# A change to a kernel

A Trainium2 kernel in Tile. Each change is traced through the code before it is run; then its result is given, and at the end why.

## The inputs

From the reference program:

~~~python
D_MODEL = 1024
BATCH = 1
SEQ = 256
DEPTH = 2
GRID_W = 64
CTX_LEN = 256
HEAD_DIM = 64
A_HEADS = 4
A_KV_HEADS = 2
A_BLOCK = 128
A_WINDOW = 128
ROPE_BASE = 10000.0
SSD_HEADS = 8
SSD_HEAD_DIM = 64
SSD_INNER = SSD_HEADS * SSD_HEAD_DIM
SSD_GROUPS = 2
SSD_STATE = 64
SSD_CONV = 5
SSD_CHUNK = 128
SSD_CONV_DIM = SSD_INNER + 2 * SSD_GROUPS * SSD_STATE
NA_HEADS = 4
NA_WIN_ROWS = 8
NA_WIN_COLS = 16
A_WIDTH = A_HEADS * HEAD_DIM
NA_WIDTH = NA_HEADS * HEAD_DIM
D_MIX = A_WIDTH + SSD_INNER + NA_WIDTH
A_IN = (A_HEADS + 2 * A_KV_HEADS) * HEAD_DIM
SSD_IN = SSD_INNER + SSD_CONV_DIM + 2 * SSD_HEADS
NA_IN = 3 * NA_WIDTH
N_IN = A_IN + SSD_IN + NA_IN
MOE_GROUPS = 4
MOE_EXPERTS = 8
MOE_TOPK = 2
D_EXPERT = 256
N_MOD = 6
RMS_EPS = 1e-6
NEG_INF = -1e30
kernel_name = 'hybrid_parallel_heads_diffusion_trunk'
F32 = jnp.float32
~~~

The reference program's inputs, by name, type and shape:

~~~text
x: float32 [1, 256, 1024]
c: float32 [1, 1024]
ctx: float32 [1, 256, 1024]
c_ctx: float32 [1024]
w_mod: float32 [2, 1024, 6144]
b_mod: float32 [2, 6144]
g_mix: float32 [2, 1024]
w_in: float32 [2, 1024, 2576]
attn_sink: float32 [2, 4]
ssd_conv_w: float32 [2, 5, 768]
ssd_conv_b: float32 [2, 768]
ssd_dt_bias: float32 [2, 2, 8]
ssd_a_log: float32 [2, 2, 8]
ssd_d: float32 [2, 8]
ssd_norm_g: float32 [2, 512]
na_rpb: float32 [2, 4, 15, 31]
w_out: float32 [2, 1024, 1024]
g_ffn: float32 [2, 1024]
w_router_group: float32 [2, 1024, 4]
b_router_group: float32 [2, 4]
w_router_expert: float32 [2, 1024, 32]
b_router_expert: float32 [2, 32]
w_exp_gate: float32 [2, 4, 8, 1024, 256]
w_exp_up: float32 [2, 4, 8, 1024, 256]
w_exp_down: float32 [2, 4, 8, 256, 1024]
g_final: float32 [1024]
~~~

## The kernel

This version passes the check below. Parts that the changes do not touch are left out, as marked.

~~~python
from contextlib import ExitStack
import concourse.bass as bass
import concourse.tile as tile
from concourse import mybir
from concourse._compat import with_exitstack
F32 = mybir.dt.float32
FR = mybir.dt.float32r
BF = mybir.dt.bfloat16
I32 = mybir.dt.int32
AF = mybir.ActivationFunctionType
ALU = mybir.AluOpType
AX = mybir.AxisListType
PSUM = bass.MemoryType.PSUM
DRAM = bass.MemoryType.DRAM
P = 128
D = 1024
KD = 8
# ... lines 18 to 33 left out
def backbone(ctx: ExitStack, tc, I, out, dbg=None):
    nc = tc.nc
    V, S, G, T = nc.vector, nc.scalar, nc.gpsimd, nc.tensor
    def dump(name, ap):
        if dbg is not None and name in dbg:
            nc.scalar.dma_start(dbg[name], ap)
    per = ctx.enter_context(tc.tile_pool(name="per", bufs=1))
    ring = ctx.enter_context(tc.tile_pool(name="ring", bufs=1))
    o1 = ctx.enter_context(tc.tile_pool(name="o1", bufs=1))
    psum = ctx.enter_context(tc.tile_pool(name="psum", bufs=1, space=PSUM))
    dram = ctx.enter_context(tc.tile_pool(name="dram", bufs=1, space=DRAM))
    BANKS = {"mm": 2, "sp": 2, "tp": 1, "ys": 1, "sd": 1, "mod": 1}
    def ps(tag, shape=(P, 512)):
        return psum.tile(list(shape), F32, tag=tag, name=tag, bufs=BANKS[tag])
    RING = {"w": 3, "x4": 4, "sp": 2, "xn": 1, "m": 1}
    NRING2 = (4, 5)
    def slot(tag, dtype=F32):
        return ring.tile([P, 2048], dtype, tag=tag, name=tag, bufs=RING[tag])
    def unit(src, tag="w", line=None):
        n = src.shape[-1]
        t = slot(tag)
# ... lines 55 to 58 left out
    def bcast_row(tile_, src, eng=nc.scalar):
        eng.dma_start(tile_, bass.AP(tensor=src.tensor, offset=src.offset, ap=[[0, P]] + list(src.ap)[-1:]))
    class Line:
        def __init__(self):
            self.last = None
        def __call__(self, i_):
            if self.last is not None:
                tc.add_manual_dep(i_.ins, self.last.ins.name,
                                  mybir.DependencyInfo(mybir.DependencyClass.NoSync, mybir.DependencyReason.DATA),
                                  reason="order on an engine")
            self.last = i_
# ... lines 70 to 72 left out
    x01 = [per.tile([P, 2, D], F32, name=f"x{i}") for i in range(2)]
# ... lines 74 to 86 left out
    modrow = dram.tile([2, 2, 4, D], F32, name="modrow")
    h2d = dram.tile([512, D], F32, name="h2d")
    MD = {}
    def mod_setup(pool, first):
# ... lines 91 to 102 left out
        else:
            start_pool(G.memset(cc, 0.0))
# ... lines 105 to 107 left out
        MD.update(cc=cc, bm=bm, pool=pool, m=slot("m"))
    mcols = {}
    def mod_gen(l, q):
# ... lines 111 to 124 left out
        msb = MD["pool"].tile([P, 512], F32, tag="msb", name="msb", bufs=1)
# ... lines 126 to 149 left out
    def rstd_of(pool, ss, n, cnt, line=None, dve_line=None):
# ... lines 151 to 155 left out
        i_ = G.tensor_tensor(rs, ms, nhalf[:, 0:cnt], op=ALU.pow)
# ... lines 157 to 159 left out
    def eight(n, dtype=F32):
        m = 2048 // n
        ts = [o1.tile([P, m, n], dtype, tag=tag, name=tag) for tag in (("oA", "oB") if m == 4 else ("oA",))]
        def at(k, cols=slice(0, n), n_=None):
            return ts[k // m][:, k % m if n_ is None else slice(k % m, k % m + n_), cols]
        return at
    ncopy = [0]
    def pcopy(dst, src):
        ncopy[0] += 1
        if ncopy[0] % 2:
            S.copy(dst, src)
        else:
            V.tensor_copy(dst, src)
    def squares(t, hv, bank="sp"):
        S.activation(ps(bank), X[t][:, hv * 512:(hv + 1) * 512], AF.Square, accum_out=ssx[:, t, hv:hv + 1])
    def split(w, n, eng=V):
        wh, wl = (a[:, :n] for a in slot("sp", FR).rearrange("p (a n) -> a p n", a=2))
        S.copy(wh, w)
        eng.tensor_tensor(wl, w, wh.bitcast(F32), op=ALU.subtract)
        return wh, wl
    def wunit(l, u):
        if (l, u) in pre:
            return pre.pop((l, u))
        return unit(I["win"][l, u], line=load_line if l else None)
    pre = {}
    def mixers(l):
# ... lines 186 to 188 left out
        with ExitStack() as es:
            big = es.enter_context(tc.tile_pool(name=f"abig{l}", bufs=1))
            tp = es.enter_context(tc.tile_pool(name=f"atmp{l}", bufs=1))
            sm = es.enter_context(tc.tile_pool(name=f"asm{l}", bufs=6))
            def s2(shape, name):
                return tp.tile([P] + shape, F32, tag="s2", name=name, bufs=6)
            def t4(shape, name, dtype=F32):
                return tp.tile([P] + shape, dtype, tag="t4", name=name, bufs=4)
            def t2(shape, name):
                return tp.tile([P] + shape, F32, tag="t2", name=name, bufs=5)
# ... lines 199 to 201 left out
            def fetch_slab(m):
                if m in (0, 4, 7):
                    t = big.tile([P, 6, NTK], F32, tag="xc", name="xc").rearrange("p k n -> p (k n)")[:, 0:2048]
                else:
                    t = MD["m"] if m in (2, 6) else slot("w" if m == 3 else "xn")
                nc.sync.dma_start(t, I["wmod"][0, 0, m])
                slabs.append(t)
            if l == 0:
                fetch_slab(0)
                pre[0, 0] = slot("w")
# ... lines 212 to 220 left out
            masks = big.tile([P, 4 * P], FR, name="masks")
# ... lines 222 to 232 left out
            def tables():
                i_ = nc.sync.dma_start(cw, I["convw"][l])
                if l:
                    load_line(i_)
# ... lines 237 to 256 left out
            xh_, xl_ = ([slot("x4", FR).rearrange("p (k n) -> p k n", k=4) for _ in range(2)] for _ in range(2))
# ... lines 258 to 261 left out
            def modulate(k, n, s, x_, eng=V):
                seg = slice(s * 256, (s + 1) * 256)
                start_dve(V.tensor_copy(xh(k, seg, n), x_))
                eng.tensor_tensor(xl(k, seg, n), x_, xh(k, seg, n).bitcast(F32), op=ALU.subtract)
            def transposed(k2, s, xn):
                p = ps(("sp", "sp", "ys", "sd", "tp", "mod", "ys", "sd")[2 * k2 + s], (P, 2, 256))
                for kk in range(2):
                    for i in range(2):
                        k = k2 * 2 + kk
                        T.transpose(p[:, kk, i * P:(i + 1) * P], xn[i][:, k * P:(k + 1) * P], ident)
# ... lines 272 to 294 left out
            def part(i):
                parts.append([a.rearrange("p (k m) -> p k m", k=2) for a in
                              split(w01[i // 2][:, (i % 2) * 1024:(i % 2 + 1) * 1024], 1024, G)])
            def main(k, tiles):
                wh, wl = (a[:, k % 2] for a in parts[k // 2])
                for c in tiles:
                    cs = slice(c * P, (c + 1) * P)
                    start_pe(T.matmul(acc[c], wh[:, cs], xh(k)[:, 0], start=(k == 0), stop=False))
                    start_pe(T.matmul(acc[c], wh[:, cs], xl(k)[:, 0], start=False, stop=False))
                    start_pe(T.matmul(acc[c], wl[:, cs], xh(k)[:, 0], start=False, stop=(k == KD - 1)))
            if l == 0:
                acc = [ps("mm"), ps("mm"), ps("sp"), ps("sp")]
# ... lines 307 to 314 left out
                for t in range(4):
                    for hv in range(2):
                        squares(t, hv, "sp")
                s1 = sm.tile([P, 4], F32, tag="ss", name="s1")
                V.tensor_tensor(s1, ssx[:, :, 0], ssx[:, :, 1], op=ALU.add)
                rs = rstd_of(sm, s1, D, 4)
# ... lines 321 to 334 left out
                def columns(m, t):
# ... lines 336 to 343 left out
                    for s in range(2):
                        seg = slice(s * 256, (s + 1) * 256)
                        b_ = bc[:, m, s:s + 1]
# ... lines 347 to 349 left out
                        if s:
                            start_dve(V.tensor_scalar_add(h_, xf(m, seg), b_))
                        else:
                            start_act(S.activation(h_, xf(m, seg), AF.Identity, bias=b_))
                    for s in range(2):
                        seg = slice(s * 256, (s + 1) * 256)
                        start_dve(V.scalar_tensor_tensor(xl(m, seg)[:, 0], xf(m, seg), bc[:, m, s:s + 1],
                                                         xh(m, seg)[:, 0].bitcast(F32), op0=ALU.add,
                                                         op1=ALU.subtract))
# ... lines 359 to 363 left out
                rsb = t4([NTK], "rsb")
# ... lines 365 to 382 left out
                pre.update({(0, u): wunit(0, u) for u in (3, 4)})
                tl = Tiles([(2, 0), (2, 1)])
            else:
                acc = []
                tl = Tiles((u, i) for u in range(3) for i in range(2))
                xn = eight(D // 2)
                xn = [xn(2 * t, n_=2).rearrange("p k n -> p (k n)") for t in range(4)]
                s1 = sm.tile([P, 4], F32, tag="ss", name="s1")
                V.tensor_tensor(s1, ssx[:, :, 0], ssx[:, :, 1], op=ALU.add)
                rs = rstd_of(sm, s1, D, 4, start_pool)
                mod_setup(tp, False)
                start_pool(G.tensor_copy(identb, ident))
                for t in range(4):
                    if t == 2:
                        S.activation(xn[t], X[t], AF.Copy, scale=rs[:, t:t + 1])
                    else:
                        V.tensor_scalar_mul(xn[t], X[t], rs[:, t:t + 1])
                ac, bc = mcols[l, 0, "a"], mcols[l, 0, "b"]
                for k2 in range(4):
                    for s in range(2):
                        p = transposed(k2, s, xn[2 * s:2 * s + 2])
# ... lines 404 to 412 left out
                        modulate(2 * k2, 2, s, x_, V if s else G)
# ... lines 414 to 437 left out
            for ct in range(6):
# ... lines 439 to 443 left out
                G.memset(xp[:, :, 0:2], 0.0)
                G.memset(xp[:, :, 258:260], 0.0)
                S.copy(xp[:, :ns, 2:258], pv)
                yh = s2([2, 256], "yh")
                S.activation(yh[:, :ns], pv, AF.Identity, bias=cb[:, ct:ct + 1], scale=cw[:, ct, 2:3])
                for k in (0, 1, 3, 4):
                    V.scalar_tensor_tensor(yh[:, :ns], xp[:, :ns, k:k + 256], cw[:, ct, k:k + 1], yh[:, :ns],
                                           op0=ALU.mult, op1=ALU.add)
                th = s2([2, 256], "th")
                S.activation(th[:, :ns], yh[:, :ns], AF.Tanh)
                V.scalar_tensor_tensor(xc[:, ct, :n].rearrange("p (s n) -> p s n", s=ns), th[:, :ns], 1.0,
                                       yh[:, :ns], op0=ALU.add, op1=ALU.mult)
# ... lines 456 to 461 left out
            outs = [ps(b) for b in (("tp", "ys", "sd", "sp") if l == 0 else ("mm", "mm", "sp", "sp"))]
            wN(wn, 400, outs)
            for t, p in enumerate(outs):
                V.tensor_tensor(u0[:, t, :], p[:, 0:16], dtb, op=ALU.add)
                S.copy(vt[:, t, :], p[:, 16:400])
            mods(l, 4 if need_ctx else 0)
            ab = sm.tile([P, 4, 16], F32, tag="sp0", name="ab", bufs=1)
            ee = sm.tile([P, 4, 16], F32, tag="sp1", name="ee", bufs=1)
            e2 = sm.tile([P, 4, 16], F32, tag="sp2", name="e2", bufs=1)
            q = sm.tile([P, 4, 16], F32, tag="sp3", name="q", bufs=1)
            V.scalar_tensor_tensor(ab, u0, -1.0, u0, op0=ALU.mult, op1=ALU.max)
            S.activation(ee, ab, AF.Exp, scale=-1.0)
            V.tensor_scalar_add(ab, ee, 2.0)
            V.reciprocal(ab, ab)
            V.tensor_tensor(ee, ee, ab, op=ALU.mult)
# ... lines 477 to 481 left out
            V.tensor_scalar_max(ab, u0, 0.0)
            V.scalar_tensor_tensor(dt, q, 2.0, ab, op0=ALU.mult, op1=ALU.add)
            av = s2([4, 16], "av")
            V.tensor_tensor(av, dt, alg[:, None, :].to_broadcast([P, 4, 16]), op=ALU.mult)
            avh = big.tile([P, 4, 16], FR, name="avh")
            avl = big.tile([P, 4, 16], FR, name="avl")
            V.tensor_copy(avh, av)
            V.tensor_tensor(avl, av, avh.bitcast(F32), op=ALU.subtract)
# ... lines 490 to 501 left out
            xnat = slot("xn").rearrange("p (t n) -> p t n", t=4)
# ... lines 503 to 524 left out
            def advance(st0, t, d, st, name):
                o = big.tile([P, 4, 64], F32, name=name)
                V.tensor_tensor(o, st0, tot[:, t, d, :, None].to_broadcast([P, 4, 64]), op=ALU.mult)
                V.tensor_tensor(o, o, st, op=ALU.add)
# ... lines 529 to 540 left out
            def ssd_chunk(t):
                tok = slice(t * P, (t + 1) * P)
                M = {}
                for g in range(2):
                    for d, tri in ((0, triLE), (1, triGE)):
                        m_ = t4([2, 4, P], "M", FR)
                        for i, a_ in enumerate((avh, avl)):
                            (G if d and i else V).tensor_tensor(
                                m_[:, i], tri[:, None, :].to_broadcast([P, 4, P]),
                                a_[:, t, 8 * d + 4 * g:8 * d + 4 * g + 4, None].bitcast(F32).to_broadcast([P, 4, P]),
# ... lines 551 to 564 left out
                for g in range(2):
# ... lines 566 to 572 left out
                    W, W2 = (t2([4, P], "W") for _ in range(2))
                    G.tensor_tensor(W, triLE[:, None, :].to_broadcast([P, 4, P]),
                                    dt[:, t, 4 * g:4 * g + 4, None].to_broadcast([P, 4, P]), op=ALU.mult)
                    G.tensor_tensor(W2, triGE[:, None, :].to_broadcast([P, 4, P]),
                                    dt[:, t, 8 + 4 * g:8 + 4 * g + 4, None].to_broadcast([P, 4, P]), op=ALU.mult)
                    G.tensor_tensor(W, W, W2, op=ALU.add)
# ... lines 579 to 618 left out
            def z_post(y, p):
                silu_half(y, p, 512)
                return [oT(2, n_=4)]
            def q_post(y, p):
                S.activation(y, p, AF.Copy, scale=0.125)
                return [oT(0, n_=2), oT(6, n_=2)]
            def ssd_gate(s):
# ... lines 626 to 638 left out
                rn = rstd_of(sm, pn[:, 0:2], 512, 2)
# ... lines 640 to 652 left out
            def attn_pair(kT, seg, voff, oidx, sinks=None, wmask=False, bias=None):
# ... lines 654 to 656 left out
                PT = [t4([4, 256], "PT") for _ in range(2)]
                for qb in range(2):
                    q0 = seg * 256 + qb * P
                    sps = []
                    for hf in range(2):
                        r = slice(64 * hf, 64 * hf + 64)
                        sp = ps("sp")
                        sps.append(sp)
                        T.matmul(sp[:, :n], oT(oidx, slice(q0, q0 + P))[r], kT[r, k0 * P:k0 * P + n],
                                 start=True, stop=not wmask)
                    for hf in range(2):
                        sp = sps[hf]
                        if wmask:
                            o = (1 - qb) * P
                            T.matmul(sp[:, o:o + P], identb, mb[:, qb], start=False, stop=True)
                        if bias is not None:
                            V.tensor_tensor(sp[:, 0:256], sp[:, 0:256], bias[hf][:, qb, :], op=ALU.add)
                        mx = sm.tile([P, 1], F32, tag="mx", name="mx")
                        V.tensor_reduce(mx, sp[:, :n], axis=AX.X, op=ALU.max)
                        if sinks is not None:
# ... lines 677 to 680 left out
                        l_ = sm.tile([P, 1], F32, tag="l", name="l_")
                        S.activation(pr[:, :n], sp[:, :n], AF.Exp, bias=mx, accum_out=l_)
                        if sinks is not None:
                            es_ = sm.tile([P, 1], F32, tag="es", name="es_")
# ... lines 685 to 707 left out
            def attn_N(i):
                nb = []
                for hf in range(2):
                    b_ = t2([2, 256], "nb")
                    nc.scalar.dma_start(b_, I["nab"][l, 2 * i + hf])
                    nb.append(b_)
# ... lines 714 to 719 left out
            if need_ctx:
# ... lines 721 to 725 left out
                S.copy(kA, tile_())
# ... lines 727 to 731 left out
                S.copy(kN[:, 0], tile_())
# ... lines 733 to 736 left out
                S.copy(kN[:, 1], tile_())
# ... lines 738 to 743 left out
            else:
                tl = Tiles([(5, 0), (5, 1), (6, 0)])
                S.copy(kA, tl.next())
                rope(kA[:, 0:256])
                S.copy(kN[:, 0], tl.next())
                S.copy(kN[:, 1], tl.next())
# ... lines 750 to 764 left out
            for k in range(KD):
                dump(f"oT{l}{k}", oT(k))
        return oT
    def projection_and_experts(l, oT):
        nt = 4 if l == 0 else 2
        nj = 2 if l == 0 else 1
        with ExitStack() as es:
            big = es.enter_context(tc.tile_pool(name=f"bbig{l}", bufs=1))
            tmp = es.enter_context(tc.tile_pool(name=f"btmp{l}", bufs=1))
# ... lines 774 to 788 stand in the diff
            fetched, extra = {}, [0]
            fetch_line = Line()
            route_line = Line()
            def eunit(c, rest=False, eng=nc.sync, part=None, line=None):
                if c in fetched:
                    return fetched.pop(c)
                p_, i, e = c // 6, c % 6 // 2, c % 2
                src = I["wexp"][l, p_ + 16 * e, i]
                if rest:
                    tag = rest_turn[extra[0] % len(rest_turn)]
                    extra[0] += 1
# ... lines 800 to 807 stand in the diff
                if tag in RING:
                    t = slot(tag)
                elif tag == "x1":
# ... lines 811 to 816 stand in the diff
                    t = ring2.tile([P, 2048], F32, tag="w2", name="w2", bufs=R2)
                if part:
                    part.append((t, src))
                else:
                    ordered(line, eng.dma_start(t, src))
                return [t[:, h * D:(h + 1) * D] for h in range(2)]
            def prefetch(*cs, line=None):
                for c in cs:
                    fetched[c] = eunit(c, line=line)
            wo = [unit(I["wout"][l, i], "w" if i < 3 else "sp").rearrange("p (k n) -> p k n", k=4) for i in range(4)]
# ... lines 827 to 833 stand in the diff
            bcast_row(br, I["br"][l], nc.sync)
            iotk = big.tile([P, P], F32, name="iotk")
            bcast_row(iotk, I["iotk"], nc.sync)
# ... lines 837 to 852 stand in the diff
                for k in range(KD):
                    T.matmul(p[:, 0:36], mcols[l, 1, "b"][:, k, j:j + 1].to_broadcast([P, P]), wr[:, k, :],
                             start=(k == 0), stop=(k == KD - 1))
                l_ = big.tile([P, 36], F32, name=f"lb{j}")
                V.tensor_tensor(l_, p[:, 0:36], br, op=ALU.add)
                w_ = wr if j == nj - 1 else big.tile([P, KD, 36], F32, name=f"wra{j}")
                V.tensor_tensor(w_, wr, mcols[l, 1, "a"][:, :, j:j + 1].to_broadcast([P, KD, 36]), op=ALU.mult)
                wra.append(w_)
                lb.append(l_)
            def rtile(shape, name, dtype=F32):
                return rt.tile([P] + shape, dtype, name=name)
# ... lines 864 to 869 left out
            O2 = sm.tile([P, nt, 2, 32], F32, tag="hT", name="O2", bufs=1)
# ... lines 871 to 873 left out
            if on_pe:
                SV = rtile([nt, 16], "SV")
                h2h = big.tile([P, nt, D], FR, name="h2h")
                h2l = big.tile([P, nt, D], FR, tag="h2l", name="h2l")
# ... lines 878 to 880 left out
            G.memset(base, 0.0)
            G.memset(base[0:1], 1.0)
            G.memset(base[32:33, :, 16:32], 512.0)
            def over(x_, *shape):
                return x_.to_broadcast([P] + list(shape))
            def small(shape, name):
                return sm.tile([P] + shape, F32, tag=name, name=name, bufs=1)
            def first_max(src, w, shape, m_, o_, name):
                c_ = small(shape[:2], name)
                wb = over(C(w)[:, None, None, :], *shape)
                V.tensor_reduce(m_, src, axis=AX.X, op=ALU.max)
                V.tensor_tensor(o_, src, over(m_[:, :, :, None], *shape), op=ALU.is_equal)
                V.tensor_tensor(o_, o_, wb, op=ALU.mult)
                V.tensor_reduce(c_, o_, axis=AX.X, op=ALU.max)
                V.tensor_tensor(o_, wb, over(c_[:, :, :, None], *shape), op=ALU.is_equal)
            def route(t0, t1):
# ... lines 897 to 899 left out
                os_ = [O2[:, ts, k].rearrange("p t (g e) -> p t g e", g=4) for k in range(2)]
                sel = sm.tile([P, 256], F32, tag="hg", name="sel", bufs=1)[:, 0:32 * n]
                sel = sel.rearrange("p (t g e) -> p t g e", t=n, g=4)
                first_max(le, "w8", [n, 4, 8], m1[:, ts], os_[0], "c1")
                V.scalar_tensor_tensor(sel, os_[0], -1e30, le, op0=ALU.mult, op1=ALU.add)
                first_max(sel, "w8", [n, 4, 8], m2[:, ts], os_[1], "c2")
                first_max(L[:, ts, None, 0:4], "w4", [n, 1, 4], gmax[:, ts], gone[:, ts], "cg")
                for o_ in os_:
# ... lines 908 to 924 left out
            def table(A_, t0, t1, line=None):
# ... lines 926 to 930 left out
                if on_pe:
# ... lines 932 to 942 left out
            def weights():
                ge, gs, e2 = small([nt, 4], "ge"), small([nt, 1], "gs"), small([nt, 1], "e2")
                route_line(V.tensor_tensor(m2, m2, m1, op=ALU.subtract))
                V.tensor_tensor(ge, L[:, :, 0:4], over(gmax, nt, 4), op=ALU.subtract)
# ... lines 947 to 956 left out
                V.tensor_tensor(wr_, wk, wp[:, :, 0], op=ALU.subtract)
                V.tensor_copy(wp[:, :, 1], wr_)
                V.tensor_tensor(wr_, wr_, wp[:, :, 1], op=ALU.subtract)
# ... lines 960 to 962 left out
                                    over(wp[:, :, :, k:k + 1], nt, 3, 16), op=ALU.mult)
            def project(t, hv, line=None):
                cs = slice(hv * 512, (hv + 1) * 512)
                p = ps("mm")
                for k in range(KD):
                    T.matmul(p, oT(k, slice(t * P, (t + 1) * P)), wo[2 * hv + k // 4][:, k % 4, :],
                             start=(k == 0), stop=(k == KD - 1))
                ordered(line, V.tensor_tensor(p, p, gr[:, t // 2, cs], op=ALU.mult))
                ordered(line, V.tensor_tensor(X[t][:, cs], X[t][:, cs], p, op=ALU.add))
# ... lines 972 to 986 stand in the diff
                    p = ps("sp", (P, 4, P))
                    for k in range(4):
                        T.transpose(p[:, k, :], X[t][:, (k4 * 4 + k) * P:(k4 * 4 + k + 1) * P], ident)
                    return p
                if last:
                    if not on_pe:
                        prefetch(2, line=load_line)
                    route(0, t)
                S.copy(xT[:, 0:4, :], transposed(0))
# ... lines 996 to 1002 stand in the diff
                    for k in ks:
                        T.matmul(pl[:, 0:36], xT[:, k, :], wra[j][:, k, :], start=(k == 0), stop=(k == KD - 1))
                logits(range(4))
                p = transposed(1)
                ordered(line, V.tensor_copy(xT[:, 4:6, :], p[:, 0:2]))
                S.copy(xT[:, 6:8, :], p[:, 2:4])
# ... lines 1009 to 1014 stand in the diff
                    G.tensor_tensor(h2[:, 512:D], X[t][:, 512:D], a2[j][:, 512:D], op=ALU.mult)
                rs = rstd_of(sm, s1, D, 1, dve_line=line)
                if last:
                    table(A1, 0, t, line)
                    if not on_pe:
                        line(V.scalar_tensor_tensor(h2[:, 0:512], h2[:, 0:512], rs, b2[j][:, 0:512], op0=ALU.mult,
                                                    op1=ALU.add))
                        S.activation(h2[:, 512:D], h2[:, 512:D], AF.Copy, scale=rs)
                        G.tensor_tensor(h2[:, 512:D], h2[:, 512:D], b2[j][:, 512:D], op=ALU.add)
                ordered(line, V.scalar_tensor_tensor(L[:, t, :], pl[:, 0:36], rs, lb[j], op0=ALU.mult, op1=ALU.add))
                if last:
                    route(t, nt)
                    rank(t, nt)
                    table(A1, t, nt)
# ... lines 1029 to 1035 stand in the diff
                        V.scalar_tensor_tensor(h2l[:, t], X[t], rs, h2h[:, t].bitcast(F32), op0=ALU.mult,
                                               op1=ALU.subtract)
                else:
                    for hv in range(2):
                        cs = slice(hv * 512, (hv + 1) * 512)
                        if not last:
                            V.scalar_tensor_tensor(h2[:, cs], X[t][:, cs], rs, a2[j][:, cs], op0=ALU.mult, op1=ALU.mult)
                            G.tensor_tensor(h2[:, cs], h2[:, cs], b2[j][:, cs], op=ALU.add)
                        i_ = (nc.sync if last else nc.scalar).dma_start(h2d[t * P:(t + 1) * P, cs], h2[:, cs])
                        if last:
                            load_line(i_)
            for i in range(2):
                dump(f"xa{l}{i}", x01[i])
            dump(f"L{l}", L)
            pp = ps("tp")
            for t in range(nt):
                T.matmul(pp[:, 0:32], onesb, Mb[:, t, :], start=(t == 0), stop=(t == nt - 1))
# ... lines 1053 to 1061 stand in the diff
                for j in range(nj):
                    g2.append(t[:, j * D:(j + 1) * D])
                    row(l, j, 5, g2[j])
            if l:
                rows_g2()
            def tokens(t):
                if not on_pe:
# ... lines 1069 to 1075 stand in the diff
                                                    bass.IndirectOffsetOnAxis(ap=itok[:, p_:p_ + 1], axis=0),
                                                    bounds_check=nt * P - 1, oob_is_err=False))
            def moe_round(first):
                A_, xg_ = A1, xg1
                if not (first or on_pe):
                    xg_ = tokens(slot("m").rearrange("p (i n) -> p i n", i=2))
                if not first:
                    A_ = sm.tile([P, 2, nt, P], BF, tag="st", name="A_", bufs=1)
                    table(A_, 0, nt)
                tokv = sm.tile([P, 16], F32, tag="tokv", name="tokv")
                slots(A_, Bc, tokv, "ys")
                if not on_pe:
                    itok = sm.tile([P, 16], I32, tag="itok", name="itok")
                    i_ = V.tensor_scalar_add(itok, tokv, BIGIDX)
                    if first:
                        route_line(i_)
# ... lines 1092 to 1098 stand in the diff
                for t in range(nt):
                    V.tensor_scalar_add(tokt[:, t], tokv, -float(t * P))
                wsl = sm.tile([P, 16], F32, tag="wsl", name="wsl")
                slots(A_, Bw, wsl, "sd")
                if nj == 2:
                    isx = sm.tile([P, 16], F32, tag="isx", name="isx")
                    isc = sm.tile([P, 16], F32, tag="isc", name="isc")
                    V.tensor_scalar(isx, tokv, 256.0 - BIGIDX, None, op0=ALU.is_lt)
                    V.tensor_scalar(isc, tokv, 256.0 - BIGIDX, None, op0=ALU.is_ge)
                if first:
# ... lines 1109 to 1113 left out
                def gather_pe(q):
                    a_, b_ = mcols[l, 1, "a"], mcols[l, 1, "b"]
                    sel = sm.tile([P, nt, 2, P], FR, tag="selg", name="sel_", bufs=1)
# ... lines 1117 to 1119 left out
                    xT = xg_.rearrange("p a b -> p (a b)").rearrange(
                        "p (k n) -> p k n", k=KD)
                    for k2 in range(4):
                        pq = ps("sp", (P, 2, 2 * P))
# ... lines 1124 to 1130 left out
                        S.activation(xT[:, k], pq[:, 0], AF.Identity, bias=b_[:, k, 0:1], scale=a_[:, k, 0:1])
                        k = 2 * k2 + 1
                        V.tensor_scalar(xT[:, k], pq[:, 1], a_[:, k, 0:1], b_[:, k, 0:1], op0=ALU.mult, op1=ALU.add)
                    return [xT[:, :, 0:P], xT[:, :, P:2 * P]]
                def gather_dma(p_):
                    xT = ab("xT").rearrange("p (k n) -> p k n", k=KD)
                    for k4 in range(2):
                        pq = ps("sp", (P, 4, P))
                        for k in range(4):
                            kk = k4 * 4 + k
                            behind(T.transpose(pq[:, k, :], xg_[:, p_ % 2, kk * P:(kk + 1) * P], ident))
                        pcopy(xT[:, k4 * 4:k4 * 4 + 4, :], pq)
                    fetch_tokens(xg_, itok, p_ + 2)
                    return xT
                def gate_up(ph, xT, ws, ks):
                    for k in ks:
                        for e in range(2):
                            behind(T.matmul(ph[64 * e:64 * e + 64, :], xT[:, k, 64 * e:64 * e + 64],
                                            ws[e][k // 4][k % 4 // 2][:, k % 2 * 512:k % 2 * 512 + 512],
                                            start=(k == 0), stop=(k == KD - 1)))
                def silu_up(ph):
                    hg = sm.tile([P, 256], F32, tag="hg", name="hg", bufs=1)
# ... lines 1153 to 1156 left out
                def gate_rows(p_):
                    if nj == 1:
                        return g2[0]
                    gs_ = ab("gs_")
                    S.activation(gs_, g2[1], AF.Copy, scale=isc[:, p_:p_ + 1])
                    V.scalar_tensor_tensor(gs_, g2[0], isx[:, p_:p_ + 1], gs_, op0=ALU.mult, op1=ALU.add)
                    return gs_
                def hidden(hg):
                    pq = ps("mm", (P, 2, P))
                    for f in range(2):
                        behind(T.transpose(pq[:, f, :], hg[:, f * P:(f + 1) * P], ident))
                    hT_ = sm.tile([P, 2, P], F32, tag="hT", name="hT_", bufs=1)
                    S.copy(hT_, pq)
                    return hT_
                def down(hT_, ws, pys=None, hvs=range(2)):
                    pys = pys or [ps("ys"), ps("sd")]
                    for hv, f, e in [(hv, f, e) for hv in hvs for f in range(2) for e in range(2)]:
                        behind(T.matmul(pys[hv][64 * e:64 * e + 64, :], hT_[:, f, 64 * e:64 * e + 64],
                                        ws[e][2][f][:, hv * 512:hv * 512 + 512],
# ... lines 1176 to 1199 stand in the diff
                    for (t, hv), bank in zip(tv, banks):
                        cs = slice(hv * 512, (hv + 1) * 512)
                        st = st_[:, t * P:(t + 1) * P]
                        pa = part[t, hv] = ps(bank)
                        behind(T.matmul(pa, st, yh[:, cs], start=True, stop=False))
                        behind(T.matmul(pa, st, yl[:, cs], start=False, stop=False))
                    return part
                def combine(y, tv, banks, part=(), final=False):
                    yh, yl, st_, yo = y
                    part, begun = dict(part), set(part)
                    for (t, hv), bank in zip(tv, banks):
                        if (t, hv) not in begun:
                            part[t, hv] = ps(bank)
                        pa = part[t, hv]
                        cs = slice(hv * 512, (hv + 1) * 512)
                        st = st_[:, t * P:(t + 1) * P]
                        if yo is not None and hv:
                            behind(T.matmul(pa, st.bitcast(F32), yo[:, cs], start=(t, hv) not in begun, stop=True))
                            continue
                        behind(T.matmul(pa, st, yh[:, cs], start=(t, hv) not in begun, stop=False))
                        behind(T.matmul(pa, st, yl[:, cs], start=False, stop=True))
                    for t, hv in tv:
                        cs = slice(hv * 512, (hv + 1) * 512)
                        V.tensor_tensor(X[t][:, cs], X[t][:, cs], part[t, hv], op=ALU.add)
                        if final:
                            squares(t, hv, "mm" if nt == 4 else "sp")
                xTs, y = {}, None
                def gather(p_):
                    if p_ in xTs or p_ > 15:
                        return
                    if on_pe:
                        xTs[p_], xTs[p_ + 1] = gather_pe(p_ // 2)
                    else:
                        xTs[p_] = gather_dma(p_)
                gather(0)
                h1, h2 = ([(t, hv) for t in range(i * nt // 2, (i + 1) * nt // 2) for hv in range(2)] for i in range(2))
                four = ("sp", "sp", "mod", "tp")
                def fetch(p_, ws, parts, part=None):
                    for i in parts:
                        for e in range(2):
                            ws[e].append(eunit(p_ * 6 + i * 2 + e, not first, part=part))
                def start(p_):
                    ws = [[], []]
                    fetch(p_, ws, range(3 if p_ < 14 else 2))
                    return ps("mm"), ws
                ahead, k0, hg = None, 0, None
                for p_ in range(16):
                    last = p_ == 15
                    ph, ws = ahead or start(p_)
                    gate_up(ph, xTs[p_], ws, range(k0, KD))
                    ahead, k0 = None, 0
                    if not g2:
                        rows_g2()
                    gs_ = gate_rows(p_)
                    hg = silu_up(ph) if not last else hg
                    pys = None
                    if last:
                        hT_ = hidden(hg)
                        pys = down(hT_, ws, hvs=(0,))
                    if last and on_pe:
                        part = opened(y, h1 + h2, four)
                    elif y:
                        combine(y, h1, four)
                    if on_pe:
                        if y and not last:
                            combine(y, h2, four[len(h1):])
                        if p_ % 2 == 0:
                            ahead, k0 = start(p_ + 1), 2
                            gate_up(ahead[0], xTs[p_ + 1], ahead[1], (0,))
                        if not last:
                            hT_ = hidden(hg)
                        if ahead:
                            gate_up(ahead[0], xTs[p_ + 1], ahead[1], (1,))
                        gather(p_ + 1)
                    else:
                        if not last:
                            hT_ = hidden(hg)
                            if y:
                                combine(y, h2, four)
                        gather(p_ + 1)
                    if p_ == 14:
# ... lines 1281 to 1283 left out
                        for c, ws_ in ((14, ws), (15, ahead[1])):
                            part = [None]
                            fetch(c, ws_, (2,), part)
                            for hv in range(2):
                                for t_, src in part[1:]:
                                    t_, src = (a_.rearrange("p (f h n) -> p f h n", f=2, h=2)[:, :, hv]
                                               for a_ in (t_, src))
                                    nc.sync.dma_start(t_, src)
                        hg = silu_up(ahead[0])
                    pys = down(hT_, ws, pys, (1,) if last else range(2))
                    y_, y = y, outputs(p_, pys, gs_, last)
                if on_pe:
                    combine(y, sorted(h1 + h2, key=lambda a_: a_[1]), four, part, True)
                else:
                    for hv, banks in enumerate((("mm", "mm", "sp", "sp"), ("mod", "tp", "ys", "sd"))):
# ... lines 1299 to 1305 stand in the diff
                for t in range(2):
                    s1 = sm.tile([P, 1], F32, tag="s1", name="s1")
                    V.tensor_tensor(s1, ssx[:, t, 0:1], ssx[:, t, 1:2], op=ALU.add)
                    rss.append(rstd_of(sm, s1, D, 1, dve_line=line))
                for t, o in enumerate(os_):
                    rs = rss[t]
                    S.activation(o[:, 0:512], o[:, 0:512], AF.Copy, scale=rs)
                    line(V.scalar_tensor_tensor(o[:, 512:D], X[t][:, 512:D], rs, gl[:, 512:D], op0=ALU.mult,
                                                op1=ALU.mult))
                    for hv in range(2):
                        cs = slice(hv * 512, (hv + 1) * 512)
                        nc.sync.dma_start(out[0, t * P:(t + 1) * P, cs], o[:, cs])
            moe_round(True)
            if l == 1:
                gl = slot("w")[:, 0:D]
                bcast_row(gl, I["gfin"], nc.sync)
                final_norm()
            else:
                pre.update({(1, u): wunit(1, u) for u in range(RING["w"])})
                for i in range(2):
                    pre[1, 0, i] = split(pre[1, 0][:, i * 1024:(i + 1) * 1024], 1024, G)
# ... lines 1327 to 1343 left out
    start_pe, start_dve, start_act, start_pool, load_line = (Line() for _ in range(5))
    def mods(l, n):
        for _ in range(n):
# ... lines 1347 to 1350 left out
def _constants(np):
# ... lines 1352 to 1365 left out
    inv = (f(1.0) / (f(10000.0) ** (np.arange(0, 32, 2, dtype=f) / f(32)))).astype(f)
# ... lines 1367 to 1377 left out
    put("w4", np.arange(4, 0, -1)[None, :])
# ... lines 1379 to 1388 left out
def _pack(inputs):
# ... lines 1390 to 1397 left out
    o["cst"][:, n:n + w] = a["b_mod"][0, :2 * D].reshape(2 * KD, P).T
# ... lines 1399 to 1401 left out
    o["xc"] = np.concatenate([a["x"][0], a["ctx"][0]], 0).reshape(4, P, D).transpose(1, 0, 2)
    o["cc"] = np.stack([a["c"][0].reshape(KD, P).T, a["c_ctx"].reshape(KD, P).T], -1)
    o["wmod"] = a["w_mod"].reshape(L, KD, P, 3, 4, 2, 256).transpose(0, 3, 1, 2, 5, 4, 6).reshape(L, 3, KD, P, 2048)
    o["wmod"][0, 0] = a["w_mod"][0][:, :2 * D].reshape(KD, P, 2, KD, P).transpose(3, 1, 0, 2, 4).reshape(KD, P, 2048)
# ... lines 1406 to 1457 left out
    cs = np.clip(cq - 8, 0, 48)
    valid = (cq[None, :] >= cs[:, None]) & (cq[None, :] < cs[:, None] + 16)
# ... lines 1460 to 1471 left out
    dn = a["w_exp_down"].reshape(L, NEXP, 1, 2, P, D).transpose(0, 1, 2, 4, 3, 5).reshape(L, NEXP, 1, P, 2048)
# ... lines 1473 to 1475 left out
def kernel(**inputs):
# ... lines 1477 to 1482 left out
    arrays, I = {}, {}
    for name, a in _pack(inputs).items():
        arrays[f"in_{name}_dram"] = a
        I[name] = nc.dram_tensor(f"in_{name}_dram", a.shape, _mybir.dt.from_np(a.dtype), kind="ExternalInput").ap()
    out = nc.dram_tensor("out_0_dram", (1, 256, D), _mybir.dt.from_np(_np.dtype("float32")), kind="ExternalOutput").ap()
# ... lines 1488 to 1491 left out
~~~

## The check

Each version is built for the chip and then run in the instruction-level simulator with its race detector on. The run must end, and the outputs must be finite and agree with the reference within bounds. A version can fail by a data race, a semaphore race, a deadlock, NaN or inf, wrong values, a read of memory that it has not written, or a refusal by the build. The simulator fills memory that was never written with NaN and refuses most reads of bytes that still belong to an earlier tile. Tile gives a tile its slot at its first write; tiles of one tag take their slots in the order in which the code first writes them, while other ready work may be reordered; a deadlock over slots is found when the kernel is built. The race detector takes semaphore waits and drains, with what follows from them, as order. Queue order serves between TensorE's matmuls and transposes, except in the row-tile case below; on another engine it does not order a compute instruction's write after an earlier compute instruction's read, whatever the distance. It also counts as data races, when nothing orders them, two engines on one PSUM bank and 32-partition quadrant, reads included; two matmuls from different row tiles of one tiling mode into one bank and quadrant; and two Pool instructions in which different Q7 cores both read or both write the same 16 partitions, the cores being counted from each operand's start partition. A wait on an engine's compute instruction covers its earlier compute instructions. Most reads of SBUF or PSUM bytes last written under another tensor's name are refused, padding included.

## Change 1, to the kernel above

~~~diff
--- before.py
+++ after.py
@@ -774,15 +774,22 @@
             sm = es.enter_context(tc.tile_pool(name=f"bsm{l}", bufs=2))
             rt = es.enter_context(tc.tile_pool(name=f"brt{l}", bufs=1))
             ring2 = es.enter_context(tc.tile_pool(name=f"ring2{l}", bufs=1))
-            def t4(shape, name, dtype=F32):
-                return tmp.tile([P] + shape, dtype, tag="t4", name=name, bufs=4)
+            def ta(shape, name, dtype=F32):
+                return tmp.tile([P] + shape, dtype, tag="ta", name=name, bufs=2)
             def ab(name):
-                return tmp.tile([P, D], F32, tag="ab", name=name, bufs=4)
+                return tmp.tile([P, D], F32, tag="ab", name=name, bufs=2)
+            def tmp8(tag):
+                return tmp.tile([P, 2048], F32, tag=tag, name=tag)
+            def spare(dtype=F32):
+                return slot("m" if l == 0 else "x4", dtype)
             R2 = NRING2[l]
             more = [] if l == 0 else ["x1"]
-            first_turn = ["sp"] + 4 * ["x4"] + ["m"] + R2 * ["w2"] + more + 3 * ["w"] + ["sp", "oB", "xn"]
+            if l == 0:
+                first_turn = ["sp"] + 4 * ["x4"] + ["m"] + R2 * ["w2"] + 3 * ["w"] + ["sp", "oB", "xn", "ab8", "tb"]
+            else:
+                first_turn = ["sp"] + 4 * ["x4"] + ["m", "tb"] + R2 * ["w2"] + more + 3 * ["w"] + ["sp", "oB", "xn"]
             rest_turn = 4 * ["x4"] + ["xn"] + R2 * ["w2"] + ([] if l == 0 else ["oB"] + 2 * ["sp"] + ["m"] + more)
-            early = {0: "g2", 2: "t4", 3: "t4"} if l == 0 else {2: "t4", 3: "t4"}
+            early = {0: "g2", 2: "tb", 3: "ta"} if l == 0 else {3: "ta"}
             c_ = [c for c in [*range(88), *range(90, 94), 88, 89, 94, 95] if c not in early]
             turn = {c: first_turn[j % len(first_turn)] for j, c in enumerate(c_)}
             turn.update(early)
@@ -800,8 +807,8 @@
                 else:
                     tag = turn[c]
                 line = fetch_line if eng is G else line
-                if tag == "t4":
-                    hs = [t4([D], "w4") for _ in range(2)]
+                if tag == "ta":
+                    hs = [ta([D], "w4") for _ in range(2)]
                     for h in range(2):
                         ordered(line, eng.dma_start(hs[h], src[:, h * D:(h + 1) * D]))
                     return hs
@@ -811,6 +818,8 @@
                     t = x01[1].rearrange("p t n -> p (t n)")
                 elif tag == "oB":
                     t = o1.tile([P, 2048], F32, tag="oB", name="oB")
+                elif tag in ("tb", "ab8"):
+                    t = tmp8(tag)
                 elif tag == "g2":
                     t = big.tile([P, 2048], F32, tag="g2", name="g2")
                 else:
@@ -827,7 +836,7 @@
             gr = slot("xn").rearrange("p (j n) -> p j n", j=2)
             for j in range(nj):
                 row(l, j, 2, gr[:, j])
-            prefetch(0, 1, *range(4, 9 if l == 0 else 8))
+            prefetch(*((0, 1, *range(4, 9)) if l == 0 else (0, 1, 2, *range(4, 8))))
             wr = sm.tile([P, KD, 36], F32, tag="selg", name="wr", bufs=1)
             nc.sync.dma_start(wr, I["wr"][l])
             br = big.tile([P, 36], F32, name="br")
@@ -837,16 +846,16 @@
             on_pe = l == 1
             a2, b2 = [], []
             if not on_pe:
-                gf = t4([D], "gf")
+                gf = ta([D], "gf")
                 bcast_row(gf, I["gffn"][l], nc.sync)
             for j in range(0 if on_pe else nj):
-                a_, b_ = ab("a2"), ab("b2")
+                a_, b_ = (tmp8("ab8")[:, i * D:(i + 1) * D] for i in range(2)) if j else (ab("a2"), ab("b2"))
                 row(l, j, 4, a_)
                 row(l, j, 3, b_)
                 V.scalar_tensor_tensor(a_, a_, 1.0, gf, op0=ALU.add, op1=ALU.mult)
                 a2.append(a_)
                 b2.append(b_)
-            prefetch(*range(9, 12) if l == 0 else range(8, 12))
+            prefetch(*range(9, 13) if l == 0 else range(8, 14))
             wra, lb = [], []
             for j in range(nj):
                 p = ps("tp")
@@ -972,15 +981,17 @@
                 squares(t, hv, "mod")
             for t in range(nt):
                 project(t, 0)
-            prefetch(12, 13)
+            prefetch(*((13, 14) if l == 0 else (14, 15)))
+            if not on_pe:
+                h2b = tmp8("tb").rearrange("p (i n) -> p i n", i=2)
             A1 = sm.tile([P, 2, nt, P], BF, tag="st", name="A1", bufs=1)
             for t in range(nt):
                 last = t == nt - 1
                 j = t // 2
                 line = Line() if last else None
-                xT = t4([KD, P], "xT")
+                xT = ta([KD, P], "xT")
                 if not on_pe:
-                    h2 = (ab if last else t4)(*([] if last else [[D]]), "h2")
+                    h2 = ab("h2") if last else h2b[:, t % 2]
                     if last:
                         G.tensor_tensor(h2[:, 0:512], X[t][:, 0:512], a2[j][:, 0:512], op=ALU.mult)
                 def transposed(k4):
@@ -996,7 +1007,7 @@
                 project(t, 1, line)
                 if last:
                     if not on_pe:
-                        prefetch(14, line=load_line)
+                        prefetch(15, line=load_line)
                     rank(0, t, line)
                 pl = ps("tp")
                 def logits(ks):
@@ -1009,6 +1020,8 @@
                 logits(range(4, KD))
                 if last and not on_pe:
                     prefetch(3, line=load_line)
+                if last:
+                    xg1 = o1.tile([P, 2, D], F32, tag="oA", name="xg_")
                 s1 = sm.tile([P, 1], F32, tag="s1", name="s1")
                 ordered(line, V.tensor_tensor(s1, ssx[:, t, 0:1], ssx[:, t, 1:2], op=ALU.add))
                 if last and not on_pe:
@@ -1029,7 +1042,7 @@
                 if on_pe:
                     S.activation(h2h[:, t], X[t], AF.Copy, scale=rs)
                     if last:
-                        xr = t4([D], "xr")
+                        xr = xg1[:, 0]
                         S.activation(xr, X[t], AF.Copy, scale=rs)
                         G.tensor_tensor(h2l[:, t], xr, h2h[:, t].bitcast(F32), op=ALU.subtract)
                     else:
@@ -1053,9 +1066,9 @@
             cmx = rtile([1], "cmx")
             nri = rtile([1], "nri", I32)
             if l == 0:
-                prefetch(15, line=load_line)
+                prefetch(16, line=load_line)
             else:
-                prefetch(2, 3)
+                prefetch(3)
             g2 = []
             def rows_g2():
                 t = big.tile([P, 2 * D if l == 0 else D], F32, tag="g2", name="g2")
@@ -1069,7 +1082,7 @@
                     for i in range(2):
                         G.memset(t[:, i, :], 0.0)
                 return t
-            xg1 = tokens(o1.tile([P, 2, D], F32, tag="oA", name="xg_"))
+            tokens(xg1)
             def fetch_tokens(xg_, itok, p_):
                 if p_ < 16:
                     fetch_line(G.indirect_dma_start(xg_[:, p_ % 2, :], None, h2d[0:nt * P, :],
@@ -1092,7 +1105,7 @@
                     for p_ in range(2):
                         fetch_tokens(xg_, itok, p_)
                     if first:
-                        fetched.update({c: eunit(c, eng=G) for c in (16, 17)})
+                        fetched.update({c: eunit(c, eng=G) for c in (17, 18)})
                 if first:
                     weights()
                 tokt = sm.tile([P, nt, 16], F32, tag="tokt", name="tokt")
@@ -1176,24 +1189,28 @@
                                         start=(f == 0), stop=(f == 1)))
                     return pys
                 def outputs(p_, pys, gs_, last):
-                    final = last and on_pe
-                    yo = t4([D], "yo") if on_pe or not last else ab("yo")
-                    yh, yl = (t4([D], n_, FR) for n_ in ("yh", "yl"))
+                    yo = None
+                    if last:
+                        yh, yl = (spare(FR).rearrange("p (i n) -> p i n", i=2)[:, i] for i in range(2))
+                        if on_pe:
+                            yo = spare()
+                        st_ = (spare(FR) if on_pe else ring2.tile([P, 2048], FR, tag="w2", name="st_", bufs=R2))
+                        st_ = st_[:, 0:nt * P]
+                    else:
+                        yh, yl = (ta([D], n_, FR) for n_ in ("yh", "yl"))
+                        st_ = sm.tile([P, nt * P], FR, tag="st", name="st_", bufs=1)
                     for hv, py in enumerate(pys):
                         cs = slice(hv * 512, (hv + 1) * 512)
-                        V.scalar_tensor_tensor(yo[:, cs], py, wsl[:, p_:p_ + 1], gs_[:, cs], op0=ALU.mult, op1=ALU.mult)
-                        if final and hv:
+                        if yo is not None and hv:
+                            V.scalar_tensor_tensor(yo[:, cs], py, wsl[:, p_:p_ + 1], gs_[:, cs], op0=ALU.mult,
+                                                   op1=ALU.mult)
                             continue
-                        S.copy(yh[:, cs], yo[:, cs])
-                        (G if last and hv else V).tensor_tensor(yl[:, cs], yo[:, cs], yh[:, cs].bitcast(F32),
-                                                                op=ALU.subtract)
-                    if last and not on_pe:
-                        st_ = tmp.tile([P, nt * P], FR, tag="ab", name="st_", bufs=4)
-                    else:
-                        st_ = sm.tile([P, nt * P], FR, tag="st", name="st_", bufs=1)
+                        V.scalar_tensor_tensor(py, py, wsl[:, p_:p_ + 1], gs_[:, cs], op0=ALU.mult, op1=ALU.mult)
+                        S.copy(yh[:, cs], py)
+                        V.tensor_tensor(yl[:, cs], py, yh[:, cs].bitcast(F32), op=ALU.subtract)
                     V.tensor_tensor(st_.rearrange("p (t n) -> p t n", t=nt), over(iotk[:, None, :], nt, P),
                                     over(tokt[:, :, p_:p_ + 1], nt, P), op=ALU.is_equal)
-                    return yh, yl, st_, yo if final else None
+                    return yh, yl, st_, yo
                 def opened(y, tv, banks):
                     yh, yl, st_, _ = y
                     part = {}
@@ -1299,7 +1316,8 @@
                         tv = [(t, hv) for t in (2, 3, 0, 1)]
                         combine(y, tv, banks, opened(y_, tv[:2], banks), True)
             def final_norm():
-                os_ = [t4([D], "o") for _ in range(2)]
+                os_ = spare().rearrange("p (t n) -> p t n", t=2)
+                os_ = [os_[:, t] for t in range(2)]
                 for t, o in enumerate(os_):
                     G.tensor_tensor(o[:, 0:512], X[t][:, 0:512], gl[:, 0:512], op=ALU.mult)
                 line, rss = Line(), []
~~~

### Trace

1. The hunks in order.
   - Hunk 1: `t4` (4 bufs) becomes `ta` (2 bufs) and `ab` drops from 4 to 2 bufs. `tmp8` makes 8 KiB tiles in `tmp`. `spare` is `slot("m")` at l=0 and `slot("x4")` at l=1. The turn lists are rebuilt.
   - Hunks 2 and 3: `eunit` learns `ta`, `tb` and `ab8`.
   - Hunks 4 and 5: prefetch ranges move. `gf` goes to `ta`, and a2/b2 of j=1 go to `ab8`.
   - Hunk 6: `h2b` is taken from `tb`, and `xT` from `ta`.
   - Hunks 7 to 11: c=15 replaces c=14, `xg1` is created earlier, `xr` becomes `xg1[:, 0]`, and c=16, 17, 18 shift.
   - Hunk 12: `outputs` scales in PSUM. On the last pass yh, yl, yo and st_ come from `spare` or `w2`.
   - Hunk 13: `os_` is two halves of one `spare`.

2. Space. `tmp` held 4×4 + 4×4 = 32 KiB per partition. At l=0 it now holds 8 (`ta`) + 8 (`ab`) + 8 (`ab8`) + 8 (`tb`) = 32 KiB. At l=1 `ab8` is never made, so the total is no larger. `spare` uses existing ring slots. No growth.

3. Turn list at l=0, R2=4. `early` is {0: g2, 2: tb, 3: ta}, so c_ begins 1, 4, 5, 6, ... This gives c=1 sp; 4 to 7 x4; 8 m; 9 to 12 w2; 13 to 15 w; 16 sp; 17 oB; 18 xn; 19 ab8; 20 tb. The prefetch (9..12) takes the four w2 slots. For 13 and 14, do w slots come free? `wo[0]` and `wo[1]` are read only by `project(t, 0)`, which precedes them in the code. c=15 follows `project(t, 1, line)`, the last reader of `wo[2]`. c=16 takes the sp slot of `wo[3]`, and c=18 the xn slot of `gr`. These close.

4. Turn list at l=1, R2=5, `early` {3: ta}: c=0 sp; 1, 2, 4, 5 x4; 6 m; 7 tb; 8 to 12 w2; 13 x1; 14 and 15 w. The prefetches (0,1,2,4..7), (8..13), (14,15), (3) match. c=3 needs both `ta` slots, which `xT` of t=0 and t=1 give back after their logits. Closed.

5. `tb` at l=0. `h2b` serves t=0, 1, 2 through halves 0, 1, 0, while t=3 uses `ab("h2")`. c=2 is prefetched into `tb` at t=3 and waits for the store of t=2. The t=3 pass does not write `h2b`. Closed on its own.

6. a2/b2 for j=1: `(tmp8("ab8")[:, i * D:(i + 1) * D] for i in range(2))`. Is that one tile cut in two? The call stands in the element expression of a generator, so Python evaluates it once for i=0 and once for i=1. Two tiles of tag `ab8` result, and the tag has one buffer, since `tmp` has bufs=1 and `tmp8` passes none. `b_` can be first written only after the tile of `a_` is released. The readers of `a_` are the two multiplies of t=2 and the two Pool multiplies of t=3. None of those reads `b_`, and the t=3 `h2` gets an `ab` slot freed after t=1. From the printed lines the wait is late but has an order: a_ uses, release, b_ load, adds. `row` is left out, so its queue and any manual order are unknown. No certain cycle follows here.

7. The same form in `outputs`: `yh, yl = (spare(FR).rearrange("p (i n) -> p i n", i=2)[:, i] for i in range(2))`. `spare(FR)` is again in the element expression, so it runs twice. By contrast, `split` writes `for a in slot("sp", FR).rearrange(...)`, where the slot is the iterable and is made once. Here yh is half 0 of one tile and yl is half 1 of another.

8. Which ring? At l=0 `spare` is `slot("m", dtype)`, and `RING` has `"m": 1`. So yh and yl of p_=15 are two tiles of tag `m` sharing a single slot. c=8 and later users of `m` come before them in the code and are finished readers by then; the two tiles remain.

9. Run the last trip at l=0, hv=0, cs = 0:512. `V.scalar_tensor_tensor(py, py, wsl..., gs_...)` scales in PSUM. `S.copy(yh[:, cs], py)` is the first write of yh, which takes the only `m` slot. Then `V.tensor_tensor(yl[:, cs], py, yh[:, cs].bitcast(F32), op=ALU.subtract)` is the first write of yl and needs an `m` slot. The slot is freed only after every access to the yh tile. Those include this subtract, which reads yh, as well as the hv=1 copy and the matmuls of `combine`.

10. Can any order satisfy step 9? The yl write waits for the release of yh, and that release waits for the yl write. It is one instruction waiting on itself, so reordering does not help. Is it reached? `moe_round(True)` runs at l=0 with p_=15, where `last` is true and `on_pe` is false, so the branch is built. A slot cycle is found at build.

11. The same lines at l=1: x4 has 4 buffers. yh, yl, yo and st_ take four tiles, and `os_` in `final_norm` takes a fifth after one is released. Two separate tiles for yh and yl cause no cycle there.

12. The rest of `outputs`. The in-place product has one PSUM tensor input and fp32 output, and the subtract likewise has one PSUM input; the Trainium skill allows VectorE at most one PSUM tensor input and requires 4-byte writes. The subtract moved from Pool to VectorE, as it must, since the skill's PSUM page says GpSimd cannot access PSUM. For p_ < 15, yh and yl use two `ta` slots, and the combine of the previous y precedes `outputs` in the code. At l=0 st_ goes to `w2`, away from the `st` slot still held by y of p_=14. Closed.

13. `xr = xg1[:, 0]` is written before it is read, under the name of the `oA` tile. At l=1 `gather_pe` later views the same tile. Its `oA` slot waits for the readers of oT, whose last projections come earlier. Closed.

14. Weighing. Step 6 delays a load and may or may not be orderable with the hidden `row`. Step 10 is a cycle on every schedule at l=0, and it is met when slots are assigned, before any value is computed. The forecast is a deadlock over the single `m` slot.

Verdict before the run: it deadlocks (chance of passing: 4 in 100).

### Result

The version deadlocked.

~~~text
DeadlockException: Deadlock detected!
Tile sp_6856 (needed by I-6857, InstTensorCopy from kernel.py::177) is waiting for a slot of tag 'sp' (without tag= or offset=, a tile's tag is its name) of pool 'ring' (bufs=2); all of that tag's slots are held by sp_4840, sp_4843.
Tile m_4769 (needed by I-4773, InstTensorTensor from kernel.py::1210) is waiting for a slot of tag 'm' (without tag= or offset=, a tile's tag is its name) of pool 'ring' (bufs=1); all of that tag's slots are held by m_4768.
If the tiles on a line above must be live at the same time, raise bufs= for their tag or give some of them another tag.
  line 1506, in kernel: with _tile.TileContext(nc) as tc:
~~~

## Trying a fix

Steps 7 to 10 found it. `m_4769`, needed by I-4773 at line 1210, is `yl`'s tile; `m_4768` is `yh`'s, in the one `m` slot. The `sp` line follows from that block. One `spare` tile must supply both halves; step 6's `ab8` slip is mended likewise.

~~~diff
--- before.py
+++ after.py
@@ -850,5 +850,9 @@
                 bcast_row(gf, I["gffn"][l], nc.sync)
             for j in range(0 if on_pe else nj):
-                a_, b_ = (tmp8("ab8")[:, i * D:(i + 1) * D] for i in range(2)) if j else (ab("a2"), ab("b2"))
+                if j:
+                    ab8 = tmp8("ab8")
+                    a_, b_ = ab8[:, 0:D], ab8[:, D:2 * D]
+                else:
+                    a_, b_ = ab("a2"), ab("b2")
                 row(l, j, 4, a_)
                 row(l, j, 3, b_)
@@ -1192,5 +1196,6 @@
                     yo = None
                     if last:
-                        yh, yl = (spare(FR).rearrange("p (i n) -> p i n", i=2)[:, i] for i in range(2))
+                        yhl = spare(FR).rearrange("p (i n) -> p i n", i=2)
+                        yh, yl = yhl[:, 0], yhl[:, 1]
                         if on_pe:
                             yo = spare()
~~~

At l=0 the last pass of `moe_round(True)` now takes one `m` tile, whose previous user, c=80, is read at p_=13. Both halves can be live together. At l=1 `yh`/`yl`, `yo`, `st_` and `os_` make four `x4` tiles for four buffers. The `ab8` load no longer waits for a release, and no space is added. What remains is a fault that the build stopped short of, in the left-out `row` or in the moved prefetches; a pass is likelier than not. Chance of passing: 77 in 100.

The patched version passed the check.

The run confirms that one `spare` tile holding both halves removes the slot cycle; the patched version was not run on a chip. It cures the fault for the check and gives up no part of the change. `yh` and `yl` now release their slot together, and at l=1 one `x4` tile fewer is made in each round. No run tested the `ab8` hunk alone, so neither its need nor its effect is proven.

## Why change 1 failed

Python evaluates a generator's element expression once per item and its first iterable once. A Tile slot passes on only after the last use of its tile, so an instruction cannot read one tile while first writing another in the same single slot. Before the change `yh` and `yl` were separate `t4` tiles, of a tag with four buffers, so the two could be live at once.

On a chip. The build stops while the instructions are being ordered, so no program exists and nothing reaches a chip.

The trace in hindsight. Steps 7 to 10 decided it.

Step 2 holds. At l=0 the four tags give 32 KiB, as before; at l=1 `ab8` is never made and the printed lines make no `ab` tile, so `ta` and `tb` give the 16 KiB that `t4` gave. Step 1 miscounts the hunks, of which there are 14: c=17 and 18 shift in hunk 12, `outputs` is hunk 13 and `os_` is hunk 14. Step 12 is too broad on the subtract: it was on Pool only for hv=1 of the last pass at l=0, and on VectorE otherwise.

Step 6 leaves out one reader of `a_`, its own scaling by `gf`, which does not change the wait it describes. It stayed open because `row` is left out. The message does not name `ab8`, and the tile of yh had its slot, so the build had likely got past the rows of `h2d` that need the t=2 add of `b2[1]`: two `ab8` tiles would then have had an order. The patched version uses one tile, so the run does not settle it. Step 13 on `oA` rested partly on omitted readers.

To carry over. When a change cuts a ring tile into halves with a generator, check whether the allocating call is in the element expression or the iterable, and compare the number of tiles made with the tag's bufs.
